# A change to a kernel

A Trainium2 kernel in raw Bass. Each change is traced through the code before it is run; then its result is given, and at the end why.

## The inputs

From the reference program:

~~~python
D_MODEL = 1024
BATCH = 1
SEQ = 256
DEPTH = 2
N_A_LAYERS = DEPTH // 2
N_B_LAYERS = DEPTH - N_A_LAYERS
EPS = 1e-6
NEG_INF = -1e30
ROPE_THETA = 10000.0
GLA_HEADS = 4
GLA_DK = D_MODEL // (2 * GLA_HEADS)
GLA_DV = D_MODEL // GLA_HEADS
GLA_GATE_RANK = 16
GLA_TAU = 16.0
GLA_CHUNK = 64
GLA_IN = 2 * GLA_HEADS * GLA_DK + 2 * GLA_HEADS * GLA_DV + GLA_GATE_RANK
NSA_HEADS = 16
NSA_KV_HEADS = 4
NSA_GROUP = NSA_HEADS // NSA_KV_HEADS
NSA_HEAD_DIM = D_MODEL // NSA_HEADS
CMP_BLOCK = 32
CMP_STRIDE = 16
CMP_HIDDEN = 4 * NSA_HEAD_DIM
SEL_BLOCK = 64
SEL_TOPK = 16
WINDOW = 512
NSA_QCHUNK = 32
NSA_IN = NSA_HEADS * NSA_HEAD_DIM + 3 * NSA_HEADS
NSA_KV_OUT = 6 * NSA_KV_HEADS * NSA_HEAD_DIM
FORCE_SCORE = 1e4
FFN_DIM = 2816
CONV_WIDTH = 3
gather_blocks = jax.vmap(jax.vmap(lambda blocks, ix: blocks[ix]))
DEPTH_2 = 1
CHUNK = 64
N_META = 16
D_MIX = D_MODEL
M_HEADS = 4
M_HEAD_DIM = (D_MIX // 2) // M_HEADS
M_WIDTH = M_HEADS * M_HEAD_DIM
CONV_W = 4
F_HEADS = 8
def setup_inputs(seed=0):
    out = dict(first_inputs(seed))
    for name, value in second_inputs(seed + 1).items():
        if name != "x":
            out[name + "_2"] = value
    return out
def setup_inputs(seed=0):
    import zlib
    import numpy as np
    out = dict(_drawn_inputs(seed))
    spreads = {}
    factors = {'gla_norm': 3.693,
     'kv_norm': 8.0,
     'cmp_pe_k': 8.0,
     'cmp_pe_v': 6.925,
     'norm_mix_2': 4.118,
     'b_igate_2': 64.0,
     'm_out_norm_2': 21.805,
     'f_q_norm_2': 8.0,
     'f_k_norm_2': 8.0,
     'norm_ffn_2': 22.996}
    for name, (base, spread) in spreads.items():
        noise = np.random.default_rng([zlib.crc32(name.encode()), seed]).standard_normal(out[name].shape)
        drawn = base * np.exp(spread * noise) if base else spread * noise
        out[name] = __import__('jax').numpy.asarray(drawn.astype(out[name].dtype))
    for name, factor in factors.items():
        out[name] = (out[name] * factor).astype(out[name].dtype)
    return out
~~~

## The kernel

This version passes the check below. Parts that the changes do not touch are left out, as marked.

~~~python
from contextlib import ExitStack
import numpy as np
import concourse.bass as bass
from concourse import mybir
F32 = mybir.dt.float32
F32R = mybir.dt.float32r
U32 = mybir.dt.uint32
ACT = mybir.ActivationFunctionType
ALU = mybir.AluOpType
AX = mybir.AxisListType
P = 128
D = 1024
KC = D // P
SEQ = 256
# ... lines 15 to 19 left out
GH, GDK, GDV, GC, GSUB = 4, 128, 256, 64, 16
# ... lines 21 to 25 left out
CB, CS = 32, 16
NCMP = (SEQ - CB) // CS + 1
CHID = 4 * ND
FF = 2816
FT = FF // P
# ... lines 31 to 33 left out
PH, PK, PQ = 8, 16, 128
NKEY = 128
RING = 6
HI = 3
def stream_plan():
    plan, at = {}, 0
    def add(name, count):
        nonlocal at
        plan[name] = (at, count)
        at += count
    add("gla_q", 4), add("gla_k", 4), add("gla_v", 8), add("gla_r", 8), add("gla_o", 8)
    add("ffn0", 3 * FT)
    add("nsa_raw", 4), add("nsa_rot_k", 4), add("nsa_q", 8), add("nsa_v", 4), add("cmp_k", 4), add("cmp_v", 4)
    add("nsa_o", 8)
    add("ffn1", 3 * FT)
# ... lines 49 to 55 stand in the diff
    for name, width in (
        ("g_mix0", KC), ("g_ffn0", KC), ("g_kv", KC), ("g_mix1", KC), ("g_ffn1", KC), ("g_mix2", KC), ("g_ffn2", KC),
        ("g_gla", KC), ("b_alpha", GH), ("conv0", 2 * FT * 4), ("conv1", 2 * FT * 4), ("conv_m", 2 * MH * MCONV),
        ("g_m", MH), ("g_fq", 1), ("g_fk", 1), ("b_forget", 1), ("b_input", 1), ("pe_k", CB // 2), ("pe_v", CB // 2),
        ("w2_k", 2 * P), ("w2_v", 2 * ND), ("w_alow", KC * GRANK), ("w_aup", GH * GDK), ("w_gates", KC * 3 * NH),
        ("w_gates2", KC * 36),
    ):
        plan[name] = (at, width)
# ... lines 64 to 66 left out
    plan, at = {}, 0
# ... lines 68 to 72 left out
        plan[name] = (at, width)
        at += width
    return plan, at
def constants():
    plan, width = const_plan()
# ... lines 78 to 85 left out
    turn = np.zeros((P, P))
# ... lines 87 to 106 left out
    put("iota", np.tile(np.arange(P, dtype=np.float32), (P, 1)))
    return c
def build(nc, stream, params, consts, keys, g_final, x_in, meta_in, out, stop=99):
    plan, n_tiles = stream_plan()
# ... lines 111 to 113 left out
    with ctx:
# ... lines 115 to 117 left out
        place = {"end": -(-slab_base // 32) * 32}
        def sb(name, shape, dt=F32):
            place[name] = place["end"]
            place["end"] += -(-4 * int(np.prod(shape[1:])) // 32) * 32
            assert place["end"] <= slab_base + slab_bytes, name
            return nc.alloc_sbuf_tensor_at(name, shape, dt, offset=place[name])
        def over(name, shape, host, at, dt=F32R):
            return nc.alloc_sbuf_tensor_at(name, shape, dt, offset=place[host] + 4 * at)
        def sem(name):
            return ctx.enter_context(nc.semaphore(name))
# ... lines 128 to 131 left out
        xn = sb("xn", [P, KC, L2])
        hT_hi, hT_lo = sb("hT_hi", [P, 2, SEQ], F32R), sb("hT_lo", [P, 2, SEQ], F32R)
        stat = sb("stat", [P, 64])
        arena = sb("arena", [P, NKEY * SEQ])
        ps = ctx.enter_context(nc.psum_tensor("ps", [P, 8, 512], F32))
# ... lines 137 to 142 left out
        def carve(start, *sizes):
            views = []
            for n in sizes:
                views.append(arena[:, start:start + n])
                start += n
            assert start <= NKEY * SEQ, start
            return views, start
        ident, iota = con("ident"), con("iota")
        (qT, kT, z, dec, bcum, qx, qb, ka, kd, kdT, vtok, rtok, att, state, ytok, yT), _ = carve(
            0, 1024, 1024, 1024, 1024, 1024, 1024, 1024, 4096, 1024, 1024, 2048, 2048, 512, 2048, 2048, 2048)
        (xs,), _ = carve(NKEY * SEQ - 3 * D, 3 * D)
        xs = xs.rearrange("p (t n) -> p t n", n=D)
        (cgate, cval, sgate, hfull), _ = carve(0, SEQ, SEQ, SEQ, SEQ)
        ring_lo = over("ring_lo", [P, RING, D], "ring", 0)
        ffn_hi = over("ffn_hi", [P, HI, D], "arena", 6144)
        ffn_w_hi = [ffn_hi[:, s, :] for s in range(HI)]
        ffn_x_hi = over("ffn_x_hi", [P, KC, SEQ], "arena", 9216)
        ffn_x_lo = over("ffn_x_lo", [P, KC, SEQ], "arena", 11264)
        (xkv, cmpraw, raw, rot, shifted, blk, hid, hidT, hvr, kcT, vcr, pc, pcT, vsw, gs, sc_a, sc_b, pt, csc), _ = carve(
            0, 2048, 1024, 3072, 3072, 2048, 1920, 512, 240, 1024, 64, 256, 1024, 1024, 1024, 96, 1024, 512, 1536, 512)
        oT = xkv
        (mqk, mo, fqk, fsq, v2, lin, wts, stm, sfx, bfx, ptf, y2T), _ = carve(
            0, 2176, 1088, 2176, 2176, 3072, 9 * L2, 2560, 2560, 1024, 448, 1280, 2048)
# ... lines 166 to 186 stand in the diff
        x_ready = sem("x_ready")
        sq_done, var_done, sd_done = sem("sq_done"), sem("var_done"), sem("sd_done")
        tok_ready = sem("tok_ready")
        t_done = sem("t_done")
        t_copied = sem("t_copied")
        small_done, fm_free = sem("small_done"), sem("fm_free")
        dve_step, act_step = sem("dve_step"), sem("act_step")
        act_rows = sem("act_rows")
        rot_done, rot_free = sem("rot_done"), sem("rot_free")
        hi_ok, lo_ok = sem("hi_ok"), sem("lo_ok")
        xhi_ok, xlo_ok = sem("xhi_ok"), sem("xlo_ok")
        cnt = {"dve": 0, "act": 0}
        def dlink(dve, ins):
            cnt["dve"] += 1
            ins.then_inc(dve_step, 1)
            dve.wait_ge(dve_step, cnt["dve"])
        def alink(act, ins):
            cnt["act"] += 1
            ins.then_inc(act_step, 1)
            act.wait_ge(act_step, cnt["act"])
        def v3(ap, n):
            return ap.rearrange("p (a n) -> p a n", n=n)
        def bcast(ap, *shape):
            return ap.broadcast_to([ap.shape[0], *shape])
# ... lines 211 to 237 left out
        def dve_norm(dve, name, gain=None):
            n = TILES[name]
            dve.wait_ge(sq_done, NBASE[name] + n)
            nc.vector.tensor_scalar(stat[:, 8:8 + n], stat[:, 0:n], 1.0 / D, EPS, ALU.mult, ALU.add).then_inc(var_done, 1)
# ... lines 242 to 250 left out
        def pe_transpose(pe, name, src, rows_of):
            first, n = TST[name]
            for i in range(n):
                pe.wait_ge(tok_ready, first + i + 1)
# ... lines 255 to 264 left out
        def dve_transpose(dve, name, cols_of, outs):
            first, n = TST[name]
# ... lines 267 to 277 left out
        def t_all(name):
            first, n = TST[name]
# ... lines 280 to 284 left out
        def w_wait(pe, n):
            pe.wait_ge(w_loaded[n % RING], 16 * (n // RING + 1))
# ... lines 287 to 292 left out
        def pe_column(pe, n, rhs, width):
            bank = fm_begin(pe)
# ... lines 295 to 299 left out
            last.then_inc(tile_done, 1)
# ... lines 301 to 304 left out
        def fm_wait(eng, k):
            kind, n = FM[k]
            eng.wait_ge(tile_done if kind == "tile" else small_done, n + 1)
# ... lines 308 to 312 left out
        def rows_wait(eng, name):
            first, n = plan[name]
            eng.wait_ge(tile_done, first + n)
        def pe_rows(pe, first, lhs, banks, n=KC):
            for k in range(n):
                w_wait(pe, first + k)
                for t, pair in enumerate(banks):
                    for half in range(2):
                        a = lhs(k, t)
                        last = nc.tensor.matmul(ps[0:a.shape[1], pair[half], :], a,
                                                ring[:, (first + k) % RING, half * 512:(half + 1) * 512],
                                                start=(k == 0), stop=(k == n - 1))
                last.then_inc(tile_done, 1)
            return last
        ROWB = [(2, 3), (4, 5)]
        def dve_residual(dve, name):
            rows_wait(dve, name)
            for t in range(TT):
                for half in range(2):
# ... lines 332 to 353 stand in the diff
            for c in range(KC):
                nc.tensor.matmul(ps[:, bank, 0:SEQ], w_hi[:, c, :], x_hi[:, c, :], start=(c == 0), stop=False)
                nc.tensor.matmul(ps[:, bank, 0:SEQ], w_hi[:, c, :], x_lo[:, c, :], start=False, stop=False)
                last = nc.tensor.matmul(ps[:, bank, 0:SEQ], w_lo[:, c, :], x_hi[:, c, :], start=False, stop=(c == KC - 1))
            last.then_inc(tile_done, 1)
        def split_rows(name, tile, buf, first, final):
            n = plan[name][0] + tile
            w_hi, w_lo = W_HI[name][tile % HI], ring_lo[:, n % RING, :]
            for t in range(TT):
                h_hi, h_lo = hT_hi[:, buf, t * P:(t + 1) * P], hT_lo[:, buf, t * P:(t + 1) * P]
                for a, w, st, sp_ in ((h_hi, w_hi, first, False), (h_hi, w_lo, False, False), (h_lo, w_hi, False, final)):
                    for half in range(2):
                        last = nc.tensor.matmul(ps[:, ROWB[t][half], :], a, w[:, half * 512:(half + 1) * 512],
                                                start=st, stop=sp_)
            last.then_inc(tile_done, 1)
        def split_hidden(dve, full, buf, step, done):
            nc.vector.tensor_copy(hT_hi[:, buf, :], full).then_inc(dve_step, 1)
            dve.wait_ge(dve_step, step)
            nc.vector.tensor_tensor(hT_lo[:, buf, :], full, hT_hi[:, buf, :].bitcast(F32), ALU.subtract).then_inc(done, 1)
        XCNT = {"ffn0": 1, "ffn1": 2, "ffn2": 3}
        def act_input(act, name, x_hi):
            act.wait_ge(t_copied, t_all(name))
            nc.scalar.activation(x_hi[:, :, :], xn[:, :, 0:SEQ], ACT.Copy).then_inc(xhi_ok, 1)
        def dve_input(dve, name, x_hi, x_lo):
            dve.wait_ge(xhi_ok, XCNT[name])
            nc.vector.tensor_tensor(x_lo[:, :, :], xn[:, :, 0:SEQ], x_hi[:, :, :].bitcast(F32), ALU.subtract).then_inc(xlo_ok, 1)
        abs_ok, ln_ok, dsub_ok, dexp_ok, dmul_ok = (sem(n) for n in ("abs_ok", "ln_ok", "dsub_ok", "dexp_ok", "dmul_ok"))
        att_done, att_ok, kdt_done, kdt_ok = (sem(n) for n in ("att_done", "att_ok", "kdt_done", "kdt_ok"))
        kv_done, state_ok, go_done, osq_ok, ovar_ok, osd_ok = (sem(n) for n in ("kv_done", "state_ok", "go_done", "osq_ok", "ovar_ok", "osd_ok"))
        c0_done, cg_done, cv_done, silu_done, h_ready = (sem(n) for n in ("c0_done", "cg_done", "cv_done", "silu_done", "h_ready"))
        shift_in, blk_ok, hid_ok, ht_done, ht_ok, kc_done, kc_ok, gate_done, gate_ok = (sem(n) for n in (
            "shift_in", "blk_ok", "hid_ok", "ht_done", "ht_ok", "kc_done", "kc_ok", "gate_done", "gate_ok"))
        cs_done, cs_ok, ce_ok, pc_ok, pct_done, pct_ok = (sem(n) for n in ("cs_done", "cs_ok", "ce_ok", "pc_ok", "pct_done", "pct_ok"))
        s_done, max_ok, exp_ok, p_ok, pt_done, pt_ok, pv_done, o_ok = (sem(n) for n in (
            "s_done", "max_ok", "exp_ok", "p_ok", "pt_done", "pt_ok", "pv_done", "o_ok"))
        mc0, msilu_ok, gab_ok, gln_ok, row_ok, col_done, col_ok = (sem(n) for n in (
            "mc0", "msilu_ok", "gab_ok", "gln_ok", "row_ok", "col_done", "col_ok"))
# ... lines 391 to 398 stand in the diff
        if stop != 99:
            last_tile = {1: plan["ffn0"][0], 2: plan["nsa_raw"][0], 3: plan["ffn1"][0], 4: plan["mix_q"][0],
                         5: plan["peer_q"][0], 6: n_tiles}[stop]
        block = ctx.enter_context(nc.Block())
        FM2 = GH * 3 + 1 + 4 + 12
        @block.sync
        def _(sp):
            for s in range(RING):
                sp.dma_start(ring[:, s, :], stream[s]).then_inc(w_loaded[s], 16)
            rounds = last_tile // RING
            with sp.Fori(1, rounds) as i:
                for s in range(RING):
                    sp.wait_ge(tile_done, i * RING + (s + 1 - RING))
                    sp.dma_start(ring[:, s, :], stream[i * RING + s]).then_inc(w_loaded[s], 16)
            for n in range(rounds * RING, last_tile):
                sp.wait_ge(tile_done, n + 1 - RING)
                sp.dma_start(ring[:, n % RING, :], stream[n]).then_inc(w_loaded[n % RING], 16)
# ... lines 416 to 425 left out
        def _(pe):
            def pe_ffn(layer):
                name, h0 = f"ffn{layer}", FT * layer
                def up(tile, bank, need, it=None):
                    split_wait(pe, name, tile, it)
                    if need is not None:
                        pe.wait_ge((cg_done, cv_done)[bank], need)
                    split_columns(name, tile, bank, ffn_x_hi, ffn_x_lo)
                def down(tile, f_par, first, last_f, need, it=None):
                    split_wait(pe, name, tile, it)
                    pe.wait_ge(h_ready, need)
                    split_rows(name, tile, f_par, first, last_f)
                def pair(tile, f, it=None):
                    for s in range(2):
                        need = None
                        if it is not None:
                            need = it * 2 + (h0 + f)
                        elif h0 + f:
                            need = h0 + f
                        up(tile + s, s, need, it)
                pe.wait_ge(xlo_ok, XCNT[name])
# ... lines 447 to 464 left out
            bank = fm_begin(pe)
# ... lines 466 to 472 left out
            for h in range(GH):
                bank = fm_begin(pe)
# ... lines 475 to 548 left out
                    nc.tensor.matmul(ps[:, 6 + (j - 1) % 2, 0:SEQ], con("turn"), rawv[:, j - 1, :],
                                     start=True, stop=True).then_inc(rot_done, 1)
# ... lines 551 to 672 left out
            bank = fm_begin(pe)
# ... lines 674 to 789 left out
            pe.wait_ge(t_copied, t_all("ffn2"))
            pe.wait_ge(keys_in, 16)
            qhTv = v3(qhT, SEQ)
            for j in range(2 * PH + 1):
                if j < 2 * PH:
                    pe_column(pe, plan["peer_q"][0] + j, xpT, SEQ)
                if j:
                    i = j - 1
                    pe.wait_ge(fm_free, fmc["pe"] - (1 if j < 2 * PH else 0))
                    if i % 4 == 0 and i >= 8:
                        pe.wait_ge(sc_ok, i // 4 - 1)
                    for t in range(TT):
                        last = nc.tensor.matmul(ps[:, 2 + 2 * (i // 4 % 2) + t, (i % 4) * P:(i % 4 + 1) * P],
# ... lines 803 to 808 stand in the diff
                for t in range(TT):
# ... lines 810 to 850 stand in the diff
            act.dma_start(prm[:, :], params).then_inc(prm_in, 16)
            act.dma_start(cst[:, :], consts).then_inc(prm_in, 16)
            act.wait_ge(dve_step, 1)
            def act_ffn(layer):
                cw = par(f"conv{layer}").rearrange("p (f s w) -> p f s w", s=2, w=4)
                n0, h0 = plan[f"ffn{layer}"][0], FT * layer
                name = f"ffn{layer}"
                def tile(f, k, need_u, need_h, need_c, it=None):
                    first = 3 * k - 1 if k else 0
                    for s, dst in enumerate((cgate, cval)):
                        act.wait_ge(tile_done, need_u + s)
                        if need_h is not None:
                            act.wait_ge((silu_done, h_ready)[s], need_h)
                        nc.scalar.activation(dst, ps[:, s, 0:SEQ], ACT.Identity, bias=cw[:, f, s, 3:4],
                                             scale=cw[:, f, s, 2:3]).then_inc(c0_done, 1)
# ... lines 866 to 869 left out
                    if 0 < k < FT - 1:
                        act.wait_ge(tile_done, need_u + 2)
# ... lines 872 to 879 left out
            def act_ahead(name):
                for tile in range(HI):
                    split_hi(act, name, tile)
# ... lines 883 to 886 left out
            rows_wait(act, "gla_v")
# ... lines 888 to 891 left out
            for buf, need in ((qx, 1), (ka, 2), (kd, 3)):
                act.wait_ge(dsub_ok, need)
                nc.scalar.activation(buf, buf, ACT.Exp, scale=1.0 / GTAU).then_inc(dexp_ok, 1)
            nc.scalar.activation(qb, bcum, ACT.Exp, scale=1.0 / GTAU).then_inc(dexp_ok, 1)
            rows_wait(act, "gla_r")
# ... lines 897 to 930 left out
            rows_wait(act, "nsa_v")
# ... lines 932 to 937 left out
            rows_wait(act, "cmp_v")
# ... lines 939 to 946 left out
            def copy_pt(u):
# ... lines 948 to 951 left out
                nc.scalar.activation(ptv[:, u % 2, 512:768], ps[:, 5, 0:256], ACT.Copy).then_inc(pt_ok, 1)
# ... lines 953 to 984 left out
            for j in range(2 * MH):
                fm_wait(act, FM2 + 1 + j)
                nc.scalar.activation(mqkv[:, j, :], ps[:, (FM2 + 1 + j) % 2, 0:L2], ACT.Copy,
                                     scale=cm[:, j, 3:4]).then_inc(mc0, 1)
# ... lines 989 to 992 left out
            rows_wait(act, "mix_v")
# ... lines 994 to 1016 left out
            for u in range(FH + 1):
# ... lines 1018 to 1025 left out
                if u:
# ... lines 1027 to 1030 left out
                    nc.scalar.activation(ptfv[:, w % 2, 0:256], ps[:, 4, 0:256], ACT.Copy)
                    nc.scalar.activation(ptfv[0:META, w % 2, 256:384], ps[0:META, 4, 256:384], ACT.Copy)
                    nc.scalar.activation(ptfv[:, w % 2, 384:512], ps[:, 5, 0:128], ACT.Copy)
                    nc.scalar.activation(ptfv[0:META, w % 2, 512:640], ps[0:META, 5, 128:256], ACT.Copy).then_inc(pt_ok, 1)
            if stop == 5:
                return
            act.wait_ge(x_ready, 12)
            act.dma_start(keysT, keys).then_inc(keys_in, 16)
            act_norm(act, "ffn2")
# ... lines 1040 to 1077 stand in the diff
                cw = par(f"conv{layer}").rearrange("p (f s w) -> p f s w", s=2, w=4)
                u0, h0 = 2 * FT * layer, FT * layer
                name = f"ffn{layer}"
                def tile(f, k, c0, step, need_s, it=None):
                    first = 3 * k - 1 if k else 0
                    for s, dst in enumerate((cgate, cval)):
                        dve.wait_ge(c0_done, c0 + s)
                        nc.vector.scalar_tensor_tensor(dst[:, 1:SEQ], ps[:, s, 0:SEQ - 1], cw[:, f, s, 1:2], dst[:, 1:SEQ],
                                                       ALU.mult, ALU.add).then_inc(dve_step, 1)
                        dve.wait_ge(dve_step, step + (s + 1))
# ... lines 1088 to 1094 left out
                    nc.vector.tensor_tensor(hfull, sgate, cval, ALU.mult).then_inc(dve_step, 1)
                    dve.wait_ge(dve_step, step + 3)
# ... lines 1097 to 1102 left out
                d0 = cnt["dve"]
# ... lines 1104 to 1110 left out
            def dve_ahead(name):
                for tile in range(HI):
                    split_lo(dve, name, tile)
# ... lines 1114 to 1117 left out
            for h in range(2 * GH):
                bank = fm_take(dve)
                dst = v3(qT if h < GH else kT, SEQ)[:, h % GH, :]
                nc.vector.tensor_copy(dst, ps[:, bank, 0:SEQ]).then_inc(fm_free, 1)
            bank = fm_take(dve)
            nc.vector.tensor_copy(dec[0:GRANK, 0:SEQ], ps[0:GRANK, bank, 0:SEQ]).then_inc(fm_free, 1)
            for h in range(GH):
                bank = fm_take(dve)
# ... lines 1126 to 1141 left out
            nc.vector.tensor_tensor(qg[:, :, 1:NS, :], bs[:, :, 1:NS, :],
                                    bcast(bs[:, :, 0:NS - 1, GSUB - 1:GSUB], GR, NS - 1, GSUB), ALU.subtract).then_inc(dsub_ok, 1)
# ... lines 1144 to 1155 left out
            nc.vector.tensor_tensor(kav, kav, bcast(kT.unsqueeze(1), NS, GH * SEQ), ALU.mult).then_inc(dmul_ok, 1)
# ... lines 1157 to 1207 left out
            for j in range(4):
                bank = fm_take(dve)
# ... lines 1210 to 1214 left out
            for j in range(13):
                if j < 12:
                    bank = fm_take(dve)
# ... lines 1218 to 1227 left out
            for b, pe_ in ((0, "pe_k"), (1, "pe_v")):
                for g in range(NKV):
                    src = shv[:, b, g, :].rearrange("p (n l e) -> p l n e", l=CB // 4, e=2)
                    lo, hi = src[:, :, 0:NCMP, 0], src[:, :, 1:NCMP + 1, 0]
# ... lines 1232 to 1326 left out
            bank = fm_take(dve)
# ... lines 1328 to 1334 left out
            for j in range(2 * MH):
                bank = fm_take(dve)
# ... lines 1337 to 1353 left out
            for j in range(12):
                bank = fm_take(dve)
                dst = v3(mo, L2)[:, j, :] if j < 4 else v3(fqk, L2)[:, j - 4, :]
# ... lines 1357 to 1416 left out
            def flogits(u):
# ... lines 1418 to 1427 left out
                nc.vector.tensor_reduce(stat[:, 33 + c:34 + c], a[:, L2:416], AX.X, ALU.max, negate=True).then_inc(max_ok, 1)
# ... lines 1429 to 1446 left out
            dve_norm(dve, "ffn2")
            dve_transpose(dve, "ffn2", own_cols, [(xpT, "g_ffn2")])
            dve_input(dve, "ffn2", peer_x_hi, peer_x_lo)
            for j in range(2 * PH):
                bank = fm_take(dve)
                nc.vector.tensor_copy(v3(qhT, SEQ)[:, j, :], ps[:, bank, 0:SEQ]).then_inc(fm_free, 1)
            scv = scs.rearrange("p (l n) -> p l n", n=NKEY)
# ... lines 1454 to 1472 stand in the diff
            for l in range(NT):
# ... lines 1474 to 1545 stand in the diff
                    last = nc.vector.tensor_tensor(part, ps[:, ROWB[t][half], :], part, ALU.add)
                last.then_inc(fin_ok, 1)
def column_tiles(w, dst):
    k, n = w.shape
    dst[...] = w.reshape(k // P, P, n // P, P).transpose(2, 1, 0, 3).reshape(n // P, P, -1)
def pack_stream(a):
    plan, total = stream_plan()
    out = np.empty((total, P, D), np.float32)
    def part(name):
        at, n = plan[name]
        return out[at:at + n]
# ... lines 1557 to 1562 left out
    for layer in range(2):
        dst = part(f"ffn{layer}")
# ... lines 1565 to 1567 left out
        dst[0], dst[1] = cols[0], cols[FT]
# ... lines 1569 to 1579 left out
    for name, key in (("cmp_k", "cmp_k_w1"), ("cmp_v", "cmp_v_w1")):
        part(name)[...] = a[key].reshape(4, 4, P, CHID).transpose(0, 2, 1, 3).reshape(4, P, D)
    w = a["w_in_2"][0]
    column_tiles(w[:, 0:512], part("mix_q"))
    column_tiles(w[:, 512:1024], part("mix_k"))
    column_tiles(w[:, 1536:2048], part("mix_og"))
    column_tiles(w[:, 2056:2568], part("mix_fq"))
    column_tiles(w[:, 2568:3080], part("mix_fk"))
    part("mix_v")[:, :, 0:512] = w[:, 1024:1536].reshape(KC, P, 512)
# ... lines 1589 to 1599 stand in the diff
    out = np.zeros((P, width), np.float32)
    def put(name, v, row=0):
        at, w = plan[name]
        v = v.reshape(v.shape[0], -1)
        out[row:row + v.shape[0], at:at + v.shape[1]] = v
    def rows(v):
        return v.reshape(-1, P).T
# ... lines 1607 to 1654 left out
~~~

## The check

Each version is built for the chip and then run in the instruction-level simulator with its race detector on. The run must end, and the outputs must be finite and agree with the reference within bounds. A version can fail by a data race, a semaphore race, a deadlock, NaN or inf, wrong values, a read of memory that it has not written, or a refusal by the build. The simulator fills memory that was never written with NaN and refuses most reads of bytes that still belong to an earlier tile.

## Change 1, to the kernel above

~~~diff
--- before.py
+++ after.py
@@ -49,7 +49,7 @@
     add("mix_q", 4), add("mix_k", 4), add("mix_og", 4), add("mix_fq", 4), add("mix_fk", 4), add("mix_v", 8)
     add("mix_o", 8)
     add("peer_q", 2 * PH)
-    add("peer", 2 * NKEY)
+    add("peer_u", NKEY), add("peer_v", NKEY)
     return plan, at
 def param_plan():
     plan, at = {}, 0
@@ -166,21 +166,23 @@
         (em, dn, hn), _ = carve(4 * 2176 - 1088 + 3072 + 9 * L2, 1024, 1024, 1024)
         (gfin, xm), _ = carve(NKEY * SEQ - 5 * D, D, D)
         xm = xm[0:META, :]
-        gates_j = arena[:, :].rearrange("p (j t) -> p j t", t=SEQ)
+        acts = arena[:, :].rearrange("p (j t) -> p j t", t=SEQ)
         route = sb("route", [P, 3, SEQ])
         onehot = sb("onehot", [P, 2, 2, 4, P])
-        (qhT, scs, tv, ti, cand, tops, topi, pa, pb, ix, eq, tmp2, keysT), _ = carve(
-            0, 4096, 4096, 512, 512, 512, 256, 256, 256, 256, 1024, 4096, 512, 2048)
+        (qhT, keysT, scs, tv, ti, cand, tops, topi, pa, pb, ix, tmp2, eq), _ = carve(
+            NKEY * SEQ - 18432, 4096, 2048, 4096, 512, 512, 512, 256, 256, 256, 256, 1024, 512, 4096)
         keysT = keysT.rearrange("p (i n) -> p i n", n=NKEY)
-        gbuf = sb("gbuf", [P, 2, SEQ])
         tmp = sb("tmp", [P, SEQ])
         colb = sb("colb", [P, 48])
         xpT = xn
         peer_x_hi = over("peer_x_hi", [P, KC, SEQ], "prm", 0)
         peer_x_lo = over("peer_x_lo", [P, KC, SEQ], "cst", P)
         assert pwidth >= KC * SEQ and P + KC * SEQ <= cplan["iota"][0]
-        peer_hi_a, peer_hi_b = over("peer_hi_a", [P, 2, D], "xn", 0), over("peer_hi_b", [P, D], "onehot", 0)
-        peer_w_hi = [peer_hi_a[:, 0, :], peer_hi_a[:, 1, :], peer_hi_b[:, :]]
+        peer_hi_a, peer_hi_u = over("peer_hi_a", [P, 2, D], "xn", 0), over("peer_hi_u", [P, D], "hT_hi", 0)
+        peer_hi_v = over("peer_hi_v", [P, D], "onehot", 0)
+        assert place["hT_lo"] == place["hT_hi"] + 8 * SEQ
+        u_w_hi = [peer_hi_u[:, :], peer_hi_a[:, 0, :], peer_hi_a[:, 1, :]]
+        v_w_hi = [peer_hi_a[:, 1, :], peer_hi_a[:, 0, :], peer_hi_v[:, :]]
         w_loaded = [sem(f"w_loaded{s}") for s in range(RING)]
         tile_done = sem("tile_done")
         prm_in, x_in_sem, meta_sem, fin_sem, keys_in = (sem(n) for n in ("prm_in", "x_in", "meta_in", "gfin_in", "keys_in"))
@@ -332,22 +334,24 @@
                     part = x[:, t, half * 512:(half + 1) * 512]
                     last = nc.vector.tensor_tensor(part, ps[:, ROWB[t][half], :], part, ALU.add)
                 last.then_inc(x_ready, 1)
-        SPLIT0 = {"ffn0": 0, "ffn1": 3 * FT, "peer": 6 * FT}
-        W_HI = {"ffn0": ffn_w_hi, "ffn1": ffn_w_hi, "peer": peer_w_hi}
-        def split_hi(act, name, tile, it=None, turns=1):
+        SPLIT0 = {"ffn0": 0, "ffn1": 3 * FT, "peer_u": 6 * FT, "peer_v": 6 * FT + NKEY}
+        W_HI = {"ffn0": ffn_w_hi, "ffn1": ffn_w_hi, "peer_u": u_w_hi, "peer_v": v_w_hi}
+        UMID = 78
+        assert UMID % RING == 0 and UMID * SEQ <= NKEY * SEQ - 18432 + 4096 + 2048
+        def split_hi(act, name, tile, it=None):
             n = plan[name][0] + tile
             turn = 16 * (n // RING + 1)
-            act.wait_ge(w_loaded[n % RING], turn if it is None else it * (16 * turns) + turn)
+            act.wait_ge(w_loaded[n % RING], turn if it is None else it * 16 + turn)
             nc.scalar.activation(W_HI[name][tile % HI], ring[:, n % RING, :], ACT.Copy).then_inc(hi_ok, 1)
-        def split_lo(dve, name, tile, it=None, turns=1):
+        def split_lo(dve, name, tile, it=None):
             n = plan[name][0] + tile
             need = SPLIT0[name] + tile + 1
-            dve.wait_ge(hi_ok, need if it is None else it * (RING * turns) + need)
+            dve.wait_ge(hi_ok, need if it is None else it * RING + need)
             nc.vector.tensor_tensor(ring_lo[:, n % RING, :], ring[:, n % RING, :], W_HI[name][tile % HI].bitcast(F32),
                                     ALU.subtract).then_inc(lo_ok, 1)
-        def split_wait(pe, name, tile, it=None, turns=1):
+        def split_wait(pe, name, tile, it=None):
             need = SPLIT0[name] + tile + 1
-            pe.wait_ge(lo_ok, need if it is None else it * (RING * turns) + need)
+            pe.wait_ge(lo_ok, need if it is None else it * RING + need)
         def split_columns(name, tile, bank, x_hi, x_lo):
             n = plan[name][0] + tile
             w_hi, w_lo = v3(W_HI[name][tile % HI], P), v3(ring_lo[:, n % RING, :], P)
@@ -391,8 +395,8 @@
         fsq_ok, fss_done, fvar_ok, fsd_ok, fn_ok = (sem(n) for n in ("fsq_ok", "fss_done", "fvar_ok", "fsd_ok", "fn_ok"))
         ms_done, mw_ok, mexp_ok, mst_ok, mnum_done, mb_done, em_ok, hn_ok, hsq_ok, hss_done, hvar_ok, hsd_ok, y2_ok = (sem(n) for n in (
             "ms_done", "mw_ok", "mexp_ok", "mst_ok", "mnum_done", "mb_done", "em_ok", "hn_ok", "hsq_ok", "hss_done", "hvar_ok", "hsd_ok", "y2_ok"))
-        qh_ok, sc_done, sc_ok, gsub_ok, gexp_ok, rt_ok, rt_done, route_ok, oh_ok, oh_used, g_done, g_ok = (sem(n) for n in (
-            "qh_ok", "sc_done", "sc_ok", "gsub_ok", "gexp_ok", "rt_ok", "rt_done", "route_ok", "oh_ok", "oh_used", "g_done", "g_ok"))
+        qh_ok, sc_done, sc_ok, gsub_ok, gexp_ok, rt_ok, rt_done, route_ok, oh_ok, eq_ok, g_done, g_ok = (sem(n) for n in (
+            "qh_ok", "sc_done", "sc_ok", "gsub_ok", "gexp_ok", "rt_ok", "rt_done", "route_ok", "oh_ok", "eq_ok", "g_done", "g_ok"))
         gelu_ok, ph_ok, fin_ok, out_sem = (sem(n) for n in ("gelu_ok", "ph_ok", "fin_ok", "out_sem"))
         print("sems left", len(nc.free_semaphores), "sbuf", nc.sbuf_bytes_remaining) if stop != 99 else None
         last_tile = n_tiles
@@ -803,6 +807,18 @@
                                                 qhTv[:, i, t * P:(t + 1) * P], keysT[:, i, :], start=True, stop=True)
                     if i % 4 == 3:
                         last.then_inc(sc_done, 1)
+            u0 = plan["peer_u"][0]
+            def expert_u(tile, it=None):
+                split_wait(pe, "peer_u", tile, it)
+                if tile >= 2:
+                    pe.wait_ge(gelu_ok, tile - 1 if it is None else it * RING + (tile - 1))
+                split_columns("peer_u", tile, tile % 2, peer_x_hi, peer_x_lo)
+            pe.wait_ge(xlo_ok, XCNT["ffn2"])
+            for tile in range(RING):
+                expert_u(tile)
+            with pe.Fori(0, UMID // RING - 1) as i:
+                for k in range(RING):
+                    expert_u(RING + k, i)
             ixv = ix.rearrange("p (a t n) -> p a t n", a=4, t=TT)
             pe.wait_ge(rt_ok, 1)
             for a in range(3):
@@ -810,41 +826,36 @@
                     last = nc.tensor.transpose(ps[:, 6 + a // 2, (a % 2) * SEQ + t * P:(a % 2) * SEQ + (t + 1) * P],
                                                ixv[:, a, t, :], ident)
             last.then_inc(rt_done, 1)
+            rest = (NKEY - UMID) // RING
+            with pe.Fori(0, rest) as i:
+                for k in range(RING):
+                    expert_u(UMID + k, i)
+            for tile in range(UMID + rest * RING, NKEY):
+                expert_u(tile)
+            def token_gates(g, b):
+                pe.wait_ge(oh_ok, g + 1)
+                for q in range(4):
+                    last = nc.tensor.matmul(ps[:, 6 + b, q * P:(q + 1) * P], onehot[:, b, 0, q, :],
+                                            onehot[:, b, 1, q, :], start=True, stop=True)
+                last.then_inc(g_done, 1)
             pe.wait_ge(route_ok, 1)
-            with pe.Fori(0, SEQ // 8) as i:
+            for b in range(2):
+                token_gates(b, b)
+            with pe.Fori(1, SEQ // 8) as i:
                 for b in range(2):
-                    pe.wait_ge(oh_ok, i * 2 + (b + 1))
-                    pe.wait_ge(g_ok, i * 2 + (b + 1))
-                    for q in range(4):
-                        last = nc.tensor.matmul(ps[:, 6 + b, q * P:(q + 1) * P], onehot[:, b, 0, q, :],
-                                                onehot[:, b, 1, q, :], start=True, stop=True)
-                    last.then_inc(g_done, 1)
-            def expert_u(tile, bank, need, it=None):
-                split_wait(pe, "peer", tile, it, 2)
-                if need is not None:
-                    pe.wait_ge(gelu_ok, need)
-                split_columns("peer", tile, bank, peer_x_hi, peer_x_lo)
-            def expert_v(tile, buf, first, last_j, need, it=None):
-                split_wait(pe, "peer", tile, it, 2)
-                pe.wait_ge(ph_ok, need)
-                split_rows("peer", tile, buf, first, last_j)
-            def step(j):
-                expert_u(2 * j - 1, j % 2, j - 1 if j >= 2 else None)
-                expert_v(2 * j, (j - 1) % 2, j == 1, False, j)
-            pe.wait_ge(xlo_ok, XCNT["ffn2"])
-            expert_u(0, 0, None)
-            for j in range(1, 4):
-                step(j)
-            LOOPS = (NKEY - 4) // 6
-            with pe.Fori(0, LOOPS) as i:
-                for k in range(6):
-                    j = 4 + k
-                    need_u, need_v = i * 6 + (j - 1), i * 6 + j
-                    expert_u(2 * j - 1, j % 2, need_u, i)
-                    expert_v(2 * j, (j - 1) % 2, False, False, need_v, i)
-            for j in range(4 + 6 * LOOPS, NKEY):
-                step(j)
-            expert_v(2 * NKEY - 1, 1, False, True, NKEY)
+                    pe.wait_ge(g_ok, i * 2 + (b - 1))
+                    token_gates(i * 2 + b, b)
+            def expert_v(tile, it=None):
+                split_wait(pe, "peer_v", tile, it)
+                pe.wait_ge(ph_ok, tile + 1 if it is None else it * RING + (tile + 1))
+                split_rows("peer_v", tile, tile % 2, tile == 0, tile == NKEY - 1)
+            for tile in range(2):
+                expert_v(tile)
+            with pe.Fori(0, (NKEY - 2) // RING - 1) as i:
+                for k in range(RING):
+                    expert_v(2 + k, i)
+            for tile in range(NKEY - RING, NKEY):
+                expert_v(tile)
         @block.scalar
         def _(act):
             act.dma_start(x[:, :, :], x_in.rearrange("(t p) d -> p t d", p=P)).then_inc(x_in_sem, 16)
@@ -1040,38 +1051,57 @@
             act_input(act, "ffn2", peer_x_hi)
             scv = scs.rearrange("p (t i n) -> p t i n", t=TT, i=2 * PH)
             for i in range(4):
+                if i == 3:
+                    split_hi(act, "peer_u", 0)
                 act.wait_ge(sc_done, i + 1)
                 for t in range(TT):
                     last = nc.scalar.activation(scv[:, t, 4 * i:4 * i + 4, :],
                                                 ps[:, 2 + 2 * (i % 2) + t, :].rearrange("p (i n) -> p i n", n=NKEY), ACT.Copy)
                 last.then_inc(sc_ok, 1)
+            for tile in range(1, HI):
+                split_hi(act, "peer_u", tile)
+            u0, v0 = plan["peer_u"][0], plan["peer_v"][0]
+            def gelu(j, tile, it=None):
+                need = u0 + tile + 1
+                act.wait_ge(tile_done, need if it is None else it * RING + need)
+                nc.scalar.activation(acts[:, j, :], ps[:, tile % 2, 0:SEQ], ACT.Gelu).then_inc(gelu_ok, 1)
+                if tile + HI < NKEY:
+                    split_hi(act, "peer_u", tile + HI, it)
+            GEXP = 8 * RING
+            with act.Fori(0, GEXP // RING) as i:
+                for k in range(RING):
+                    gelu(i * RING + k, k, i)
             act.wait_ge(gsub_ok, 1)
             nc.scalar.activation(tops, tops, ACT.Exp).then_inc(gexp_ok, 1)
+            with act.Fori(0, (UMID - GEXP) // RING) as i:
+                for k in range(RING):
+                    gelu(i * RING + (GEXP + k), GEXP + k, i)
             act.wait_ge(route_ok, 1)
-            act.sem_inc(g_ok, 2)
+            rest = (NKEY - HI - UMID) // RING
+            with act.Fori(0, rest) as i:
+                for k in range(RING):
+                    gelu(i * RING + (UMID + k), UMID + k, i)
+            for tile in range(UMID + rest * RING, NKEY):
+                gelu(tile, tile)
+            for tile in range(2):
+                split_hi(act, "peer_v", tile)
             with act.Fori(0, SEQ // 8) as i:
                 for b in range(2):
-                    act.wait_ge(g_done, i * 2 + (b + 1))
-                    nc.scalar.activation(gates_j[:, :, bass.ds(i * 8 + 4 * b, 4)],
-                                         ps[:, 6 + b, :].rearrange("p (t j) -> p j t", j=NKEY), ACT.Copy).then_inc(g_ok, 1)
+                    act.wait_ge(eq_ok, i * 2 + (b + 1))
+                    for q in range(4):
+                        last = nc.scalar.activation(onehot[:, b, 1, q, :], onehot[:, b, 1, q, :], ACT.Copy,
+                                                    scale=route[:, 2, bass.ds(i * 8 + (4 * b + q), 1)])
+                    last.then_inc(oh_ok, 1)
             act.wait_ge(g_done, SEQ // 4)
-            act_ahead("peer")
-            def gelu(par_, need_a, need_h):
-                act.wait_ge(tile_done, need_a)
-                if need_h is not None:
-                    act.wait_ge(ph_ok, need_h)
-                nc.scalar.activation(gbuf[:, par_, :], ps[:, par_, 0:SEQ], ACT.Gelu).then_inc(gelu_ok, 1)
-            n0 = plan["peer"][0]
-            gelu(0, n0 + 1, None)
-            split_hi(act, "peer", HI)
-            with act.Fori(0, (NKEY - 2) // 6) as i:
-                for j in range(1, 7):
-                    gelu(j % 2, i * 12 + (n0 + 2 * j), i * 6 + (j - 1))
-                    split_hi(act, "peer", 2 * j - 1 + HI, i, 2)
-                    act.wait_ge(tile_done, i * 12 + (n0 + 2 * j + 1))
-                    split_hi(act, "peer", 2 * j + HI, i, 2)
-            j = NKEY - 1
-            gelu(j % 2, n0 + 2 * j, j - 1)
+            split_hi(act, "peer_v", 2)
+            rest = (NKEY - HI) // RING
+            with act.Fori(0, rest) as i:
+                for k in range(RING):
+                    act.wait_ge(tile_done, i * RING + (v0 + k + 1))
+                    split_hi(act, "peer_v", k + HI, i)
+            for tile in range(rest * RING, NKEY - HI):
+                act.wait_ge(tile_done, v0 + tile + 1)
+                split_hi(act, "peer_v", tile + HI)
         @block.vector
         def _(dve):
             def dve_ffn(layer):
@@ -1454,19 +1484,39 @@
             NL = TT * 2 * PH
             tvv, tiv = v3(tv, PK), v3(ti.bitcast(U32), PK)
             dve.wait_ge(sc_ok, 4)
-            def top16(lists, src, vals, idxs):
+            UPRE = UMID + HI
+            lo_at = {"n": HI}
+            for tile in range(HI):
+                split_lo(dve, "peer_u", tile)
+            def next_lo():
+                if lo_at["n"] < UPRE:
+                    split_lo(dve, "peer_u", lo_at["n"])
+                    lo_at["n"] += 1
+            def top16(lists, src, vals, idxs, every):
                 for part in range(2):
                     for l in range(lists):
                         last = nc.vector.max(vals[:, l, 8 * part:8 * part + 8], src[:, l, :])
-                    dlink(dve, last)
+                        if l % every == every - 1 or l == lists - 1:
+                            last.then_inc(dve_step, 1)
+                            cnt["dve"] += 1
+                            next_lo()
+                    dve.wait_ge(dve_step, cnt["dve"])
                     for l in range(lists):
                         last = nc.vector.max_index(idxs[:, l, 8 * part:8 * part + 8], vals[:, l, 8 * part:8 * part + 8], src[:, l, :])
-                    dlink(dve, last)
+                        if l % every == every - 1 or l == lists - 1:
+                            last.then_inc(dve_step, 1)
+                            cnt["dve"] += 1
+                            next_lo()
+                    dve.wait_ge(dve_step, cnt["dve"])
                     if part == 0:
                         for l in range(lists):
                             last = nc.vector.match_replace(src[:, l, :], vals[:, l, 0:8], src[:, l, :], -3.0e38)
-                        dlink(dve, last)
-            top16(NL, scv, tvv, tiv)
+                            if l % every == every - 1 or l == lists - 1:
+                                last.then_inc(dve_step, 1)
+                                cnt["dve"] += 1
+                                next_lo()
+                        dve.wait_ge(dve_step, cnt["dve"])
+            top16(NL, scv, tvv, tiv, 8)
             NT = TT * PH
             pairs = tv.rearrange("p (l h k) -> p l h k", h=2, k=PK)
             candv = v3(eq, PK * PK)
@@ -1474,72 +1524,103 @@
                 last = nc.vector.tensor_tensor(candv[:, l, :].rearrange("p (a b) -> p a b", b=PK),
                                                bcast(pairs[:, l, 0, :].unsqueeze(2), PK, PK),
                                                bcast(pairs[:, l, 1, :].unsqueeze(1), PK, PK), ALU.add)
-            dlink(dve, last)
+                if l % 4 == 3:
+                    last.then_inc(dve_step, 1)
+                    cnt["dve"] += 1
+                    next_lo()
+            dve.wait_ge(dve_step, cnt["dve"])
             topv, topiv = v3(tops, PK), v3(topi.bitcast(U32), PK)
-            top16(NT, candv, topv, topiv)
+            top16(NT, candv, topv, topiv, 4)
             dlink(dve, nc.vector.tensor_copy(tmp[:, 32:32 + NT], topv[:, :, 0]))
             nc.vector.tensor_tensor(topv, topv, bcast(tmp[:, 32:32 + NT].unsqueeze(2), NT, PK), ALU.subtract).then_inc(gsub_ok, 1)
+            next_lo()
             pau, pbu = pa.bitcast(U32), pb.bitcast(U32)
             nc.vector.tensor_scalar(pau, topi.bitcast(U32), 4, None, ALU.logical_shift_right)
             dlink(dve, nc.vector.tensor_scalar(pbu, topi.bitcast(U32), 15, None, ALU.bitwise_and))
             ixf = ix.rearrange("p (a n) -> p a n", a=4)
-            ident_i = v3(cand, PK)
             nc.vector.tensor_copy(cand, ti.bitcast(U32))
             nc.vector.tensor_copy(tmp2[:, 0:256], pau)
             dlink(dve, nc.vector.tensor_copy(tmp2[:, 256:512], pbu))
+            next_lo()
             kf = cand.rearrange("p (l h k) -> p l h k", h=2, k=PK)
             eqv = eq.rearrange("p (l k c) -> p l k c", k=PK, c=PK)
-            io = bcast(iota[:, 0:PK].unsqueeze(1).unsqueeze(1), NT, PK, PK)
+            QL = NT // 4
+            io = bcast(iota[:, 0:PK].unsqueeze(1).unsqueeze(1), QL, PK, PK)
             for a in range(2):
                 place = tmp2[:, 256 * a:256 * (a + 1)].rearrange("p (l k) -> p l k", k=PK)
-                dlink(dve, nc.vector.tensor_tensor(eqv, bcast(place.unsqueeze(3), NT, PK, PK), io, ALU.is_equal))
-                dlink(dve, nc.vector.tensor_tensor(eqv, eqv, bcast(kf[:, :, a, :].unsqueeze(2), NT, PK, PK), ALU.mult))
-                dlink(dve, nc.vector.tensor_reduce(ixf[:, a, :], eqv, AX.X, ALU.add))
+                for l in range(0, NT, QL):
+                    e = eqv[:, l:l + QL]
+                    dlink(dve, nc.vector.tensor_tensor(e, bcast(place[:, l:l + QL].unsqueeze(3), QL, PK, PK), io, ALU.is_equal))
+                    dlink(dve, nc.vector.tensor_tensor(e, e, bcast(kf[:, l:l + QL, a, :].unsqueeze(2), QL, PK, PK), ALU.mult))
+                    next_lo()
+                    dlink(dve, nc.vector.tensor_reduce(ixf[:, a, l * PK:(l + QL) * PK], e, AX.X, ALU.add))
+                    next_lo()
             dve.wait_ge(gexp_ok, 1)
             dlink(dve, nc.vector.tensor_reduce(tmp[:, 0:NT], topv, AX.X, ALU.add))
             dlink(dve, nc.vector.reciprocal(tmp[:, 16:16 + NT], tmp[:, 0:NT]))
             nc.vector.tensor_tensor(ixf[:, 2, :].rearrange("p (l k) -> p l k", k=PK), topv,
                                     bcast(tmp[:, 16:16 + NT].unsqueeze(2), NT, PK), ALU.mult).then_inc(rt_ok, 1)
+            print("lo in routing", lo_at["n"], "of", UPRE)
+            with_loop = (UPRE - lo_at["n"]) // RING
+            if with_loop:
+                first = lo_at["n"]
+                with dve.Fori(0, with_loop) as i:
+                    for k in range(RING):
+                        split_lo(dve, "peer_u", first + k, i)
+                lo_at["n"] += with_loop * RING
+            while lo_at["n"] < UPRE:
+                next_lo()
             dve.wait_ge(rt_done, 1)
             nc.vector.tensor_copy(route[:, 0:2, :], v3(ps[:, 6, :], SEQ))
             nc.vector.tensor_copy(route[:, 2, :], ps[:, 7, 0:SEQ]).then_inc(route_ok, 1)
-            dve.wait_ge(route_ok, 1)
-            d0 = cnt["dve"]
-            def onehots(b, t, need, step):
+            rest = (NKEY - UPRE) // RING
+            with dve.Fori(0, rest) as i:
+                for k in range(RING):
+                    split_lo(dve, "peer_u", UPRE + k, i)
+            for tile in range(UPRE + rest * RING, NKEY):
+                split_lo(dve, "peer_u", tile)
+            def onehots(b, t, need):
                 if need is not None:
                     dve.wait_ge(g_done, need)
-                nc.vector.tensor_tensor(onehot[:, b, 0], bcast(iota.unsqueeze(1), 4, P),
-                                        bcast(route[:, 0, bass.ds(t, 4)].unsqueeze(2), 4, P), ALU.is_equal)
-                nc.vector.tensor_tensor(onehot[:, b, 1], bcast(iota.unsqueeze(1), 4, P),
-                                        bcast(route[:, 1, bass.ds(t, 4)].unsqueeze(2), 4, P), ALU.is_equal).then_inc(dve_step, 1)
-                dve.wait_ge(dve_step, step)
-                nc.vector.tensor_tensor(onehot[:, b, 1], onehot[:, b, 1],
-                                        bcast(route[:, 2, bass.ds(t, 4)].unsqueeze(2), 4, P), ALU.mult).then_inc(oh_ok, 1)
+                for a in range(2):
+                    last = nc.vector.tensor_tensor(onehot[:, b, a], bcast(iota.unsqueeze(1), 4, P),
+                                                   bcast(route[:, a, bass.ds(t, 4)].unsqueeze(2), 4, P), ALU.is_equal)
+                last.then_inc(eq_ok, 1)
+            def gated(b, t, need):
+                a = acts[:, :, bass.ds(t, 4)]
+                dve.wait_ge(g_done, need)
+                nc.vector.tensor_tensor(a, a, ps[:, 6 + b, :].rearrange("p (t j) -> p j t", j=NKEY), ALU.mult).then_inc(g_ok, 1)
+            dve.wait_ge(route_ok, 1)
             for b in range(2):
-                onehots(b, 4 * b, None, d0 + b + 1)
-            with dve.Fori(1, SEQ // 8) as i:
+                onehots(b, 4 * b, None)
+            for tile in range(2):
+                split_lo(dve, "peer_v", tile)
+            dve.wait_ge(gelu_ok, NKEY)
+            with dve.Fori(0, SEQ // 8 - 1) as i:
                 for b in range(2):
-                    onehots(b, i * 8 + 4 * b, i * 2 + (b - 1), i * 2 + (d0 + b + 1))
-            cnt["dve"] = d0 + SEQ // 4
-            def gated(par_, j, need, step):
-                g = gbuf[:, par_, :]
-                dve.wait_ge(gelu_ok, need)
-                nc.vector.tensor_tensor(g, g, gates_j[:, j, :], ALU.mult).then_inc(dve_step, 1)
-                dve.wait_ge(dve_step, step + 1)
-                split_hidden(dve, g, par_, step + 2, ph_ok)
-            dve_ahead("peer")
-            dve.wait_ge(g_ok, 2 + SEQ // 4)
-            d0 = cnt["dve"]
-            gated(0, 0, 1, d0)
-            split_lo(dve, "peer", HI)
-            with dve.Fori(0, (NKEY - 2) // 6) as i:
-                for j in range(1, 7):
-                    gated(j % 2, i * 6 + j, i * 6 + (j + 1), i * 12 + (d0 + 2 * j))
-                    for tile in (2 * j - 1 + HI, 2 * j + HI):
-                        split_lo(dve, "peer", tile, i, 2)
-            j = NKEY - 1
-            gated(j % 2, j, j + 1, d0 + 2 * j)
-            rows_wait(dve, "peer")
+                    onehots(b, i * 8 + (4 * b + 8), i * 2 + (b + 1))
+                    gated(b, i * 8 + 4 * b, i * 2 + (b + 1))
+            for b in range(2):
+                g = SEQ // 4 - 2 + b
+                gated(b, 4 * g, g + 1)
+            dve.wait_ge(g_ok, SEQ // 4)
+            v0, d0 = plan["peer_v"][0], cnt["dve"]
+            for j in range(2):
+                split_hidden(dve, acts[:, j, :], j, d0 + j + 1, ph_ok)
+            split_lo(dve, "peer_v", 2)
+            def behind(tile, j, done, step, it=None):
+                dve.wait_ge(tile_done, done)
+                split_hidden(dve, acts[:, j, :], tile % 2, step, ph_ok)
+                if tile + HI < NKEY:
+                    split_lo(dve, "peer_v", tile + HI, it)
+            rest = (NKEY - HI) // RING
+            with dve.Fori(0, rest) as i:
+                for k in range(RING):
+                    behind(k, i * RING + (k + 2), i * RING + (v0 + k + 1), i * RING + (d0 + 3 + k), i)
+            for tile in range(rest * RING, NKEY - 2):
+                behind(tile, tile + 2, v0 + tile + 1, d0 + 3 + tile)
+            cnt["dve"] = d0 + NKEY
+            rows_wait(dve, "peer_v")
             for t in range(TT):
                 for half in range(2):
                     part = x[:, t, half * 512:(half + 1) * 512]
@@ -1589,11 +1670,9 @@
     part("mix_v")[:, :, 512:1024] = w[:, 3080:3592].reshape(KC, P, 512)
     part("mix_o")[...] = a["w_out_2"][0].reshape(KC, P, D)
     column_tiles(a["peer_query_2"][0], part("peer_q"))
-    dst = part("peer")
-    u = a["peer_u_2"][0].reshape(NKEY, NKEY, KC, P).transpose(1, 3, 2, 0).reshape(NKEY, P, D)
-    v = a["peer_v_2"][0].reshape(NKEY, NKEY, D).transpose(1, 0, 2)
-    dst[0], dst[1::2][:NKEY - 1] = u[0], u[1:]
-    dst[2::2], dst[2 * NKEY - 1] = v[:NKEY - 1], v[NKEY - 1]
+    u = a["peer_u_2"][0].reshape(NKEY, NKEY, KC, P).transpose(1, 3, 2, 0)
+    part("peer_u")[...] = u.reshape(NKEY, P, D)
+    part("peer_v")[...] = a["peer_v_2"][0].reshape(NKEY, NKEY, D).transpose(1, 0, 2)
     return out
 def pack_params(a):
     plan, width = param_plan()
~~~

### Trace

1. Hunks in order.
 - The stream region "peer" becomes "peer_u" (128 tiles) and "peer_v" (128).
 - Arena: `gates_j` becomes `acts`; the routing carve moves to 14336; `gbuf` (2 KiB) goes. High parts sit over `xn`, `hT_hi`/`hT_lo` and `onehot`.
 - `SPLIT0`, `W_HI`, `UMID` = 78; the `turns` arguments go.
 - Semaphore `oh_used` goes and `eq_ok` comes.
 - PE: u tiles on banks 0/1, route transposes and gates on 6/7, v rows on 2-5.
 - ACT: gelu into `acts`, one-hot scaling, `hi` splits.
 - DVE: low splits inside the routing, quarters of `eq`, gates multiplied into `acts`, hidden splits.
 - `pack_stream` writes the two parts.

2. Stream numbers. Before the peer part: 32 + 66 + 28 + 8 + 66 + 28 + 8 + 16 = 252. So u0 = 252 (slot 0), v0 = 380 (slot 2), total 508. Every loop advances 6 tiles, so slot, parity and tile % 3 stay fixed per k, and `it * 16 + turn` gains one ring round per trip. `hi_ok` starts at 132 after the two ffn parts, which equals 6*FT. Packing gives u as [j, p, kc, i] and v as [j, i, D], the same content as before.

3. Carve: 4096+2048+4096+3*512+4*256+1024+512+4096 = 18432, ending exactly at 32768. qhT 14336-18432, keysT to 20480, scs to 24576, ix 27136-28160, tmp2 to 28672, eq to 32768. Does `eq` hit `xs` (29696 up)? PE reads `xs` in the ffn2 transposes; DVE waits for those before copying xpT and fills `eq` much later. The keys DMA waits for `x_ready` 12, so y2T and the mix buffers (up to 23056) are finished.

4. Early gelu writes. `acts` j = 0..77 ends at 19968, inside qhT and keysT. gelu(j) waits `tile_done` u0+j+1, and PE issues u tiles after all score matmuls. The Trainium skill's TensorE page says matmuls complete in program order, so both are consumed. j >= 78 comes after `route_ok`, raised by DVE after `rt_done`, so scs, eq, tops and ix are dead.

5. Overlays. `peer_hi_a` needs 2048 of the 2176 words of `xn`. ACT writes it only after `sc_done` 4: PE has finished the peer_q columns, and DVE's x_lo read precedes the qhT copies PE waited for. `peer_hi_u` is 4096 B over two adjacent 2048 B buffers, which the assert checks; their ffn1 readers precede `x_ready` 12. u tiles 125, 126, 127 use a1, hT, a0. v0 takes a1 and v1 takes a0 after gelu(127), which has seen all 128 u tiles done. v2 takes onehot b=0 after `g_done` 64. hT is rewritten by `split_hidden` after `gelu_ok` 128.

6. Does split_hi(peer_u, 0) before `sc_done` 4 stall? Stream tile 252 loads at `tile_done` 247. ACT has already given `sc_ok` 3, and `sc_done` 3 followed column j=12, `tile_done` 249. No cycle.

7. PE u loops: 0-5 static, 12 trips give 6-77, then the transposes, 8 trips give 78-125, then 126 and 127. Tile 6 waits `gelu_ok` 5, so gelu(4) has left bank 0; tile 77 waits 76; tile 127 waits 126. Tile 0 on bank 0 follows the j=16 wait for all `fm_free`.

8. Deadlock over `gsub_ok`? ACT stops after gelu(47), having made hi(50). DVE must not ask for tile 51 before `gsub_ok`. Calls: start 3; first `top16` 5 passes by 4 = 20, n=23; candidates 4, n=27; second `top16` 20, n=47. The highest tile asked for is 46. After `gsub_ok`: 2 calls, then 2*4*2 = 16, n=65. Tile 64 needs gelu(61), past the Exp, which needs only `gsub_ok`. Two trips cover 65-76, then 77-80. hi(80) needs gelu(77), before ACT's `route_ok` wait. PE reaches `rt_ok` after tile 77, already raised by DVE before the tiles 65-80; it then raises `rt_done`. Closed.

9. Tail of u. DVE: 7 trips 81-122, then 123-127. ACT: 7 trips gelu 78-119, then 120-127, with hi(127) at gelu(124). Neither side asks beyond the other.

10. Same-engine dependencies in routing. Each pass ends in `dve.wait_ge(dve_step, cnt["dve"])`, and the last list of each pass carries an increment (31 % 8 = 7, 15 % 4 = 3). The low splits between them touch only ring and high parts. Quarter shapes: e [P,4,16,16], place [P,4,16,1], kf [P,4,1,16], output 64 columns. All three steps are linked.

11. Gates, first trips. DVE makes one-hots 0 and 1 (`eq_ok` 1, 2); ACT scales four rows, `oh_ok`; PE matmuls, `g_done`. DVE trip 0, b=0: one-hot 2 waits `g_done` 1, then gated group 0. PE group 2 waits `g_ok` 1 for bank 6 and `oh_ok` 3. Middle, i=15, b=1: PE group 31 waits `g_ok` 30, meaning group 29 has left bank 7. Last: DVE trip 30 makes 62 and 63 and gates 60 and 61; the tail gates 62 and 63 at t=248, 252. PE's read of onehot[b,0] is ordered through `eq_ok`, ACT, `oh_ok`. The scale [P,1] with a register offset matches the ffn's `cw[:, f, s, 2:3]` form.

12. Is gating early against gelu? `dve.wait_ge(gelu_ok, NKEY)` precedes it. gated has one PSUM input, shapes [P,128,4], and the orientation (route 0 on partitions, route 1 as j) matches both weights. `dve.wait_ge(g_ok, SEQ // 4)` closes the read-after-write before `split_hidden`. The removed `sem_inc(g_ok, 2)` is matched by the shifted PE waits and the unguarded first two groups.

13. v phase. Hidden j=0,1 use steps d0+1, d0+2. behind(0) waits `tile_done` v0+1, writes j=2 into buffer 0 at step d0+3, then lo(3). Trip 10, k=3: tile 63, j=65, step d0+66. Static 120-125 ends at j=127, step d0+128; lo(127) comes at tile 124. PE: 0, 1, 20 trips 2-121, then 122-127, waiting `ph_ok` tile+1. ACT: hi 3-122, then 123-127. DVE's buffer write at tile waits PE's tile, and PE's tile waits a hidden part made two tiles earlier. No cycle. Banks 2-5 were emptied before `sc_ok` 4; start only at tile 0.

14. Left out: the sync tail. Its waits are not printed; `ph_ok` still ends at 128, and `tile_done` at 508.

15. Weighing: no fault was found. The riskiest access is gelu writing over qhT and keysT while routing runs, closed by `act.wait_ge(tile_done, ...)` behind the score matmuls and by the `UMID` assert. The next is the 47-against-51 margin at `gsub_ok`. The forecast is a pass.

Verdict before the run: it passes the check (chance of passing: 88 in 100).

### Result

The version passed the check.

## Why change 1 passed

A near version deadlocked:

~~~text
DeadlockException: Deadlock detected!
simulate(): machine quiescent with 30 timeline(s) still parked — deadlock:
  core 0 I-2894: parked on SemWait { wait: SyncWait { sync_type: semaphore, id: 200, ant_name: Some("sc_ok"), wait_mode: sem_ge_imm, wait_value: Some(1), wait_reg: None }, receive_overhead_ns: 29 }
  core 0 I-4507: parked on SemWait { wait: SyncWait { sync_type: semaphore, id: 100, ant_name: Some("w_loaded0"), wait_mode: sem_ge_imm, wait_value: Some(688), wait_reg: None }, receive_overhead_ns: 8 }
[cut]
~~~

From that version to this one:

~~~diff
--- before.py
+++ after.py
@@ -1050,7 +1050,8 @@
             act_norm(act, "ffn2")
             act_input(act, "ffn2", peer_x_hi)
-            split_hi(act, "peer_u", 0)
             scv = scs.rearrange("p (t i n) -> p t i n", t=TT, i=2 * PH)
             for i in range(4):
+                if i == 3:
+                    split_hi(act, "peer_u", 0)
                 act.wait_ge(sc_done, i + 1)
                 for t in range(TT):
~~~

The easiest place to break is the first early split of the u stream. `split_hi(act, "peer_u", 0)` handles stream tile 252, in ring slot 0, so it waits for `w_loaded[0]` to reach 16·(252//6+1) = 688. The sync engine loads that tile only after `tile_done` reaches 252+1−6 = 247, which is `peer_q` column j=10 (236+11).

In the near version this split stood before the score loop, so ACT parked on it having given no `sc_ok`. PE finished column j=9 (`tile_done` 246). Then, at i=8, it met `pe.wait_ge(sc_ok, i // 4 - 1)`, which asks for 1. The load needed 247, so the cycle closed. The message shows both ends: a wait on `sc_ok` with value 1, and one on `w_loaded0` with value 688.

The passing version holds the split behind `if i == 3:`. By then ACT has issued three rounds of copies. PE's waits at i=8 and i=12 ask only for `sc_ok` 1 and 2, and `sc_done` 3 already follows column j=12, `tile_done` 249. The deciding rule comes from the code: a ring slot is refilled only once the tile six places earlier is consumed, so nothing that PE needs in order to reach and consume that tile may stand behind a wait on the refill.

On a chip. No chip run of this version is shown, and a pass in the simulator leaves that open.

The trace in hindsight. The forecast was right. Step 6 decided it: it asks whether the early split stalls and closes it with `sc_ok` 3 and `tile_done` 249, both of which recount correctly. Step 15 ranked the `qhT`/`keysT` overwrite and the 47-against-51 margin above this place, though the near run broke here. The margin recounts: 3+20+4+20 = 47 low parts before `gsub_ok`, while ACT's program places 51 high parts before its own wait on `gsub_ok`. The pass settles that margin and the early gelu writes for the simulator. Step 14 rested on the left-out sync tail; steps 3 and 5 relied partly on transpose and `ffn1` lines that are not printed.

To carry over. When work on a ring-fed stream is started early on an engine that also drains another engine's PSUM, compute the `tile_done` value its tile's load needs and check that reaching it needs no drain placed after the new wait.
